# A change to a kernel

A Trainium2 kernel in Tile. Each change is traced through the code before it is run; then its result is given, and at the end why.

## The inputs

From the reference program:

~~~python
D_MODEL = 1024
BATCH = 1
SEQ = 512
DEPTH = 2
CHUNK = 64
N_META = 16
Q_BLOCK = 128
EPS = 1e-6
N_BRANCH = 4
CONV_W = D_MODEL // 4
CONV_K = 3
MLSTM_HEADS = 4
MLSTM_HEAD_DIM = D_MODEL // 16
MLSTM_W = MLSTM_HEADS * MLSTM_HEAD_DIM
S5_GROUP_CH = 16
S5_W = D_MODEL // 4
S5_GROUPS = S5_W // S5_GROUP_CH
S5_STATE = 64
S5_DT_MIN = 1e-3
S5_DT_MAX = 1e-1
S5_C_SCALE = 0.5
MLA_HEADS = 8
MLA_NOPE = 64
MLA_ROPE = 32
MLA_V = 64
MLA_Q_LORA = 3 * D_MODEL // 8
MLA_KV_LORA = D_MODEL // 4
ROPE_THETA = 10000.0
MLA_W = MLA_HEADS * MLA_V
BRANCH_WIDTHS = (CONV_W, MLSTM_W, S5_W, MLA_W)
MIX_W = CONV_W + MLSTM_W + S5_W + MLA_W
D_FF = 4 * D_MODEL
IN_SPLITS = (
    N_BRANCH * D_MODEL,
    CONV_W, CONV_W, CONV_W,
    MLSTM_W, MLSTM_W, MLSTM_W, MLSTM_W,
    MLSTM_HEADS, MLSTM_HEADS,
    S5_W,
    MLA_Q_LORA, MLA_KV_LORA, MLA_ROPE,
)
IN_W = sum(IN_SPLITS)
kernel_name = "chunk_causal_gated_hybrid_encoder"
~~~

The reference program's inputs, by name, type and shape:

~~~text
x: float32 [1, 512, 1024]
meta: float32 [16, 1024]
norm_gains: float32 [2, 4, 1024]
w_in: float32 [2, 1024, 6824]
conv_w: float32 [2, 3, 256]
mlstm_gate_b: float32 [2, 8]
mlstm_norm: float32 [2, 256]
s5_a_re: float32 [2, 16, 64]
s5_a_im: float32 [2, 16, 64]
s5_log_step: float32 [2, 16]
s5_b_re: float32 [2, 16, 64, 16]
s5_b_im: float32 [2, 16, 64, 16]
s5_c_re: float32 [2, 16, 16, 64]
s5_c_im: float32 [2, 16, 16, 64]
s5_d: float32 [2, 256]
s5_glu: float32 [2, 256, 512]
mla_q_norm: float32 [2, 384]
mla_kv_norm: float32 [2, 256]
mla_w_uq: float32 [2, 384, 768]
mla_w_ukv: float32 [2, 256, 1024]
w_branch: float32 [2, 1280, 1024]
w_out: float32 [2, 1024, 1024]
mlp_w1: float32 [2, 1024, 4096]
mlp_w2: float32 [2, 4096, 1024]
~~~

## The kernel

This version passes the check below. Parts that the changes do not touch are left out, as marked.

~~~python
import math
from contextlib import ExitStack
import numpy as np
import concourse.bass as bass
import concourse.tile as tile
from concourse import mybir
from concourse._compat import with_exitstack
F32 = mybir.dt.float32
F32R = mybir.dt.float32r
I32 = mybir.dt.int32
AF = mybir.ActivationFunctionType
ALU = mybir.AluOpType
AX = mybir.AxisListType
DEPTH = 2
D = 1024
META = 16
T = 528
TS = (0, 16, 144, 272, 400, 528)
CUT = 272
HALF = ((0, CUT), (CUT, T))
LAST = ((META, CUT), (CUT, T))
EPS = 1e-6
NEG = -1e30
NC = 132
TWO_PI_1 = 6.28125
TWO_PI_2 = 0.0019353071795864769
MAGIC = 12582912.0
SC = 96 ** -0.5
U_IN = 0
U_UKV = U_IN + 54
U_GLU = U_UKV + 2
U_BR = U_GLU + 1
U_OUT = U_BR + 10
U_W1 = U_OUT + 8
U_W2 = U_W1 + 32
NU = U_W2 + 32
U_UQ = NU
RAW = 3
NHALF = 16
HSZ = 8 * CUT
P_NG, P_CW, P_GB, P_MN = 0, 32, 38, 39
P_ARE, P_AIM, P_LS = 41, 49, 57
P_QN, P_KN, P_DT = 65, 68, 70
NPAR = 78
C_ID, C_TRI, C_MASK, C_BONE = 0, 128, 256, 260
NCST = 262
class Model:
    GRAIN = 16
    def __init__(self):
        self.base, self.seen, self.rings = {}, {}, {}
    def opened(self, t, tag, bufs):
        ring = self.rings.setdefault(tag, [])
        at = 0.0
        if len(ring) >= bufs:
            at = float(self.seen[ring.pop(0)][1].max())
        ring.append(t.name)
        w = math.prod(t.shape[1:])
        self.seen[t.name] = (w, np.full((2, 4, -(-w // self.GRAIN)), at))
    def cells(self, ap):
        m = self.seen.get(ap.name)
        if m is None:
            return None
        dims = [tuple(d) for d in ap.ap]
        p0, f0 = divmod(ap.offset, m[0])
        span = sum((n - 1) * s for s, n in dims[1:])
        g = self.GRAIN
        return m[1][:, p0 // 32:(p0 + dims[0][1] - 1) // 32 + 1, f0 // g:(f0 + span) // g + 1]
    def issue(self, eng, cost, out, ins, lat, fresh=True):
        o, t = self.cells(out), eng.t
        cs = [c for c in map(self.cells, ins) if c is not None]
# ... lines 71 to 80 left out
        self.last = max(self.last, eng.t + lat)
    last = 0.0
class Pool:
    def __init__(self, pool, bufs, model):
        self.pool, self.bufs, self.model = pool, bufs, model
    def tile(self, shape, dtype, tag=None, name=None, bufs=None):
        bufs = bufs or self.bufs
        k = {} if tag is None else {"tag": tag, "bufs": bufs}
        t = self.pool.tile(shape, dtype, name=name, **k)
        self.model.opened(t, tag or name, bufs)
        return t
class Engine:
    def __init__(self, eng, model, cost, note):
        self.eng, self.model, self.cost, self.note, self.t = eng, model, cost, note, 0.0
    def __getattr__(self, name):
        f = getattr(self.eng, name)
        def call(*a, **k):
            out = k.get("out", a[0] if a else None)
            ins = [x for x in a[1:] + tuple(k.values()) if hasattr(x, "offset") and x is not out]
            n = math.prod((k["in_"] if name == "tensor_reduce" else out).shape[1:])
            self.model.issue(self, self.cost(name, n), out, ins, 0.13)
            i = f(*a, **k)
            if self.note:
                self.note(i)
            return i
        return call
class Tensor:
    def __init__(self, eng, model, note):
        self.eng, self.model, self.note, self.t = eng, model, note, 0.0
    def matmul(self, out, lhsT, rhs, start, stop):
        n = math.prod(rhs.shape[1:])
        cost = 0.006 + max(0.21, n / 600.0) if rhs.dtype == F32 else 0.002 + max(0.053, n / 2400.0)
        self.model.issue(self, cost, out, (lhsT, rhs), 0.21, start)
        i = self.eng.matmul(out, lhsT=lhsT, rhs=rhs, start=start, stop=stop)
        if self.note:
            self.note(i)
    def transpose(self, out, in_, identity):
        self.model.issue(self, 0.11, out, (in_, identity), 0.21)
        i = self.eng.transpose(out, in_, identity)
        if self.note:
            self.note(i)
def dve_cost(name, n):
    if name == "reciprocal":
        return 0.07 + 0.0062 * n
    return 0.07 + n * (0.00065 if name in ("tensor_copy", "tensor_scalar") else 0.00104)
def act_cost(name, n):
    return 0.09 + 0.00083 * n
@with_exitstack
def trunk(ctx, tc, xT, wall, wuq, par, s5bc, cst, rot, augq, augk, out, dbg=None):
    nc = tc.nc
    note = getattr(dbg, "note", None)
    model = Model()
    PE = Tensor(nc.tensor, model, note)
    V = Engine(nc.vector, model, dve_cost, note)
    S = Engine(nc.scalar, model, act_cost, note)
    def pool(name, bufs, **k):
        return Pool(ctx.enter_context(tc.tile_pool(name=name, bufs=bufs, **k)), bufs, model)
    cp = pool(name="cp", bufs=1)
    big = pool(name="big", bufs=1)
    wraw = pool(name="wraw", bufs=RAW)
    whi = pool(name="whi", bufs=3)
    wlo = pool(name="wlo", bufs=3)
    tp = pool(name="tp", bufs=2)
    wk = pool(name="wk", bufs=5)
    sm = pool(name="sm", bufs=2)
# ... lines 146 to 148 left out
    dr = ctx.enter_context(tc.tile_pool(name="dr", bufs=1, space=bass.MemoryType.DRAM))
    ctx.enter_context(tc.manual_schedule())
    def mm_t():
        return mmp.tile([128, 512], F32, tag="mm", name="mm")
    def mx_t():
        return mxp.tile([128, 512], F32, tag="mx", name="mx")
    def ac_t():
        return acp.tile([128, 512], F32, tag="ac", name="ac")
    def wk_t():
        return wk.tile([128, T], F32, tag="wk", name="wk")
    def tq():
        return tp.tile([128, CUT], F32, tag="tq", name="tq", bufs=6)
    def gt_t():
        return tp.tile([128, CUT], F32, tag="gt", name="gt", bufs=2)
    def acc_t(n):
        return tp.tile([128, CUT], F32, tag="acc", name="acc", bufs=3)[:, :n]
    free = list(range(NHALF))
    class Half:
        def __init__(self):
            assert free, "no half arena is free"
            self.id = free.pop(0)
            self.t = big.tile([128, HSZ], F32, tag=f"H{self.id}", name=f"H{self.id}")
        def v(self, o, a, n):
            return self.t[:, o:o + a * n].rearrange("p (a n) -> p a n", n=n)
        def free(self):
            free.append(self.id)
    def release(*hs):
        for h in hs:
            for x in (h.hs if hasattr(h, "hs") else [h]):
                x.free()
    class Wide:
        def __init__(self):
            self.hs = [Half(), Half()]
            self.t = [h.v(0, 4, T) for h in self.hs]
        def at(self, m, c0, c1):
            return self.t[m // 4][:, m % 4, c0:c1]
    class Tok:
        def __init__(self):
            self.hs = [Half(), Half()]
            self.t = [h.v(0, 8, b - a) for h, (a, b) in zip(self.hs, HALF)]
        def at(self, m, c0, c1):
            i = c0 // CUT
            return self.t[i][:, m, c0 - HALF[i][0]:c1 - HALF[i][0]]
    def flat(ap):
        return lambda m, c0, c1: ap[:, m, c0:c1]
    def r(ap):
        return ap.bitcast(F32R)
    cs = cp.tile([128, NCST], F32, name="cs")
    pr = cp.tile([128, DEPTH, NPAR], F32, name="pr")
    ones = cp.tile([128, 128], F32, name="ones")
    zeros = cp.tile([4, 1], F32, name="zeros")
    ident = cs[:, C_ID:C_ID + 128]
    tri = cs[:, C_TRI:C_TRI + 128]
    pk = cp.tile([128, T], F32, name="pk")
    hspill = dr.tile([128, 8, T], F32, name="hspill")
    def tt(out, a, b, op):
        V.tensor_tensor(out=out, in0=a, in1=b, op=op)
    def ts(out, a, s1, op0, s2=None, op1=None):
        if op1 is None:
            V.tensor_scalar(out=out, in0=a, scalar1=s1, scalar2=None, op0=op0)
        else:
            V.tensor_scalar(out=out, in0=a, scalar1=s1, scalar2=s2, op0=op0, op1=op1)
    def stt(out, a, s, b, op0, op1):
        V.scalar_tensor_tensor(out=out, in0=a, scalar=s, in1=b, op0=op0, op1=op1)
    def act(out, a, func, **k):
        S.activation(out=out, in_=a, func=func, **k)
    def copy(out, a, scale=1.0):
        act(out, a, AF.Copy, scale=scale)
    def vcopy(out, a):
        V.tensor_copy(out, a)
    def split(hi, lo, x):
        copy(r(hi), x)
        tt(r(lo), x, hi, ALU.subtract)
    def rsqrt(v, n, rows=128):
        y = sm.tile([128, 8], F32, tag="rs_y", name="rs_y", bufs=4)[:rows, :n]
        t = sm.tile([128, 8], F32, tag="rs_t", name="rs_t")[:rows, :n]
        ts(y.bitcast(I32), v.bitcast(I32), 1, ALU.logical_shift_right)
        ts(y.bitcast(I32), y.bitcast(I32), -1.0, ALU.mult, float(0x5F3759DF), ALU.add)
        for _ in range(3):
            tt(t, y, y, ALU.mult)
            stt(t, t, -0.5, v, ALU.mult, ALU.mult)
            stt(y, t, 1.5, y, ALU.add, ALU.mult)
        return y
    def exp_exact(out, x, shape):
        def w(tag):
            t = sm.tile([128, 20], F32, tag=tag, name=tag, bufs=1)
            return t[:, :math.prod(shape)].rearrange("p (a b) -> p a b", b=shape[1])
        xc, k, q, p2 = w("ex_x"), w("ex_k"), w("ex_q"), w("ex_p")
        ts(xc, x, -87.0, ALU.max, 88.0, ALU.min)
        ts(k, xc, 1.4426950408889634, ALU.mult, MAGIC, ALU.add)
        ts(k, k, MAGIC, ALU.subtract)
        stt(xc, k, -0.693145751953125, xc, ALU.mult, ALU.add)
        stt(xc, k, -1.42860677e-06, xc, ALU.mult, ALU.add)
        ts(q, xc, 1.0 / 5040, ALU.mult)
        for f in (720.0, 120.0, 24.0, 6.0, 2.0, 1.0):
            stt(q, q, 1.0 / f, xc, ALU.add, ALU.mult)
        ts(p2.bitcast(I32), k, 127.0, ALU.add, 8388608.0, ALU.mult)
        stt(out, q, 1.0, p2, ALU.add, ALU.mult)
    def chunks_of(n):
        return [(0, 0), (128, 0)] + ([(n - 128, 384 - n)] if n > 256 else [])
    def col_sums(acc, n):
        ps = mx_t()
        ch = chunks_of(n)
        for i, (o, _) in enumerate(ch):
            PE.matmul(ps[:, i:i + 1], lhsT=acc[:, o:o + 128], rhs=ones[:, 0:1], start=True, stop=True)
        return ps[:, :len(ch)]
    def rows_of(y, n):
        dg = tq()
        pb = mx_t()
        for i, (o, skip) in enumerate(chunks_of(n)):
            a, b = o + skip, o + 128
            ts(dg[:, a:b], ident[:, skip:], y[:, i:i + 1], ALU.mult)
        for i, (o, skip) in enumerate(chunks_of(n)):
            a, b = o + skip, o + 128
            PE.matmul(pb[:, a:b], lhsT=ones, rhs=dg[:, a:b], start=True, stop=True)
        return pb[:, :n]
    def sumsq(acc, src, first, scale=1.0):
        if first:
            act(acc, src, AF.Square, scale=scale)
        else:
            sq = tq()[:, :acc.shape[1]]
            act(sq, src, AF.Square, scale=scale)
            tt(acc, acc, sq, ALU.add)
    def rnorm(acc, n, inv):
        ps = col_sums(acc, n)
        m = ps.shape[1]
        v = sm.tile([128, 4], F32, tag="cn_v", name="cn_v")[:, :m]
        ts(v, ps, inv, ALU.mult, EPS, ALU.add)
        return rsqrt(v, m)
    def prod(ps, terms, first=True, fin=True):
        n = len(terms)
        for i, (wh, wl, xh, xl) in enumerate(terms):
            PE.matmul(ps, lhsT=wh, rhs=xh, start=(first and i == 0), stop=False)
            PE.matmul(ps, lhsT=wh, rhs=xl, start=False, stop=False)
            PE.matmul(ps, lhsT=wl, rhs=xh, start=False, stop=(fin and i == n - 1))
    def terms(w, off, nk, xh, xl, c0, c1):
        hi, lo = w
        return [(hi[:, off + k * 128:off + k * 128 + 128], lo[:, off + k * 128:off + k * 128 + 128],
                 r(xh(k, c0, c1)), r(xl(k, c0, c1))) for k in range(nk)]
    gens = []
    SLACK = 2.5
    def spawn(g):
        e = [g, 0.0]
        gens.append(e)
        return e
    def step(e):
        model.last = PE.t
        try:
            x = next(e[0])
            e[1] = {0: PE.t, "w": PE.t + 0.01}.get(x, max(V.t, S.t) + 0.3)
        except StopIteration:
            gens.remove(e)
    def tick():
        while True:
            ran = False
            for e in list(gens):
                if e in gens and e[1] <= PE.t and max(V.t, S.t) < PE.t + SLACK:
                    step(e)
                    ran = True
            if not ran:
                return
    def drain(*es):
        while any(e in gens for e in es):
            PE.t = max(PE.t, min(e[1] for e in es if e in gens))
            for e in es:
                if e in gens:
                    step(e)
            for e in list(gens):
                if e not in es and e[1] <= PE.t:
                    step(e)
    order, extra = [], {}
    for l in range(DEPTH):
        def br(b, u):
            return sum([[U_IN + 22 + b * 8 + m] + ([u + m // 4] if m % 4 == 0 else []) for m in range(8)], [])
# ... lines 323 to 331 left out
    ptr = [0, 0, 0]
    def load():
        if ptr[0] < len(order):
            l_, u = order[ptr[0]]
            ap, n = (wuq[l_, u - U_UQ], 768) if u >= U_UQ else (wall[l_, u], 1024)
            raw = wraw.tile([128, 1024], F32, tag="raw", name="raw")
            nc.sync.dma_start(out=raw[:, :n], in_=ap)
            raws[ptr[0]] = (raw, n)
            ptr[0] += 1
    def cut():
        raw, n = raws.pop(ptr[1])
        key = order[ptr[1]]
        if key in extra:
            hi, lo = extra.pop(key)
        else:
            hi = whi.tile([128, 1024], F32R, tag="hi", name="hi")
            lo = wlo.tile([128, 1024], F32R, tag="lo", name="lo")
        copy(hi[:, :n], raw[:, :n])
        tt(lo[:, :n], raw[:, :n], hi[:, :n].bitcast(F32), ALU.subtract)
        units[ptr[1]] = (hi, lo)
        ptr[1] += 1
        load()
    def W(l_, u):
        assert order[ptr[2]] == (l_, u), (order[ptr[2]], l_, u)
        while ptr[1] <= min(ptr[2] + 1, len(order) - 1):
            cut()
        ptr[2] += 1
        return units.pop(ptr[2] - 1)
    def place(keys):
        hs = []
        for i in range(0, len(keys), 2):
            a, b = Half(), Half()
            hs += [a, b]
            for j, key in enumerate(keys[i:i + 2]):
                extra[key] = (r(a.t[:, j * 1024:j * 1024 + 1024]), r(b.t[:, j * 1024:j * 1024 + 1024]))
        return hs
    def gain(l, gi, m):
        return pr[:, l, P_NG + gi * 8 + m:P_NG + gi * 8 + m + 1]
    def scaled(l, gi, m, h, XH, XL, c0, c1):
        a, hi = h.at(m, c0, c1), XH.at(m, c0, c1)
        copy(r(hi), a, scale=gain(l, gi, m))
        stt(r(XL.at(m, c0, c1)), a, gain(l, gi, m), hi, ALU.mult, ALU.subtract)
    def stat_cols(h, c0, c1):
        acc = acc_t(c1 - c0)
        for m in range(8):
            sumsq(acc, h.at(m, c0, c1), m == 0)
            if m % 2:
                yield 0
        yield
        y = rnorm(acc, c1 - c0, 1.0 / D)
        yield
        return y
    def stat_rows(h, c0, c1, R):
        y = yield from stat_cols(h, c0, c1)
        copy(R[:, c0:c1], rows_of(y, c1 - c0))
    def stat_keep(h, c0, c1, keep):
        y = yield from stat_cols(h, c0, c1)
        vcopy(keep[:, :y.shape[1]], y)
    def chain(l, gi, h, y, acc, c0, c1, keep=None, nxt=None, then=None, store=False):
        n = c1 - c0
        if keep is None:
            rr = rnorm(acc, n, 1.0 / D)
        else:
            ps = col_sums(acc, n)
            m = ps.shape[1]
            q = sm.tile([128, 4], F32, tag="ch_q", name="ch_q")[:, :m]
            v = sm.tile([128, 4], F32, tag="ch_v", name="ch_v")[:, :m]
            tt(q, keep[:, :m], keep[:, :m], ALU.mult)
            stt(v, ps, 1.0 / D, q, ALU.mult, ALU.mult)
            tt(v, v, q, ALU.mult)
            ts(v, v, EPS, ALU.add)
            rr = rsqrt(v, m)
            tt(rr, rr, q, ALU.mult)
        yield
        P = rows_of(rr, n)
        yield 0
        for m in range(8):
            t = tq()[:, :n]
            a = h.at(m, c0, c1)
            stt(t, y.at(m, c0, c1), gain(l, gi, m), P, ALU.mult, ALU.mult)
            tt(a, a, t, ALU.add)
            if nxt:
                scaled(nxt[0], nxt[1], m, h, nxt[2], nxt[3], c0, c1)
            if store:
                nc.sync.dma_start(out=out[:, m, c0 - META:c1 - META], in_=a)
            yield 0
        if then:
            yield from then
    def conv(l, c, u, cb, yh, yl):
        yield
        y = wk_t()
        def cw(k):
            return pr[:, l, P_CW + c * 3 + k:P_CW + c * 3 + k + 1]
        ts(y, u[:, 0:T], cw(0), ALU.mult)
        stt(y, u[:, 1:T + 1], cw(1), y, ALU.mult, ALU.add)
        stt(y, u[:, 2:T + 2], cw(2), y, ALU.mult, ALU.add)
        tt(y, y, cb, ALU.mult)
        split(yh[:, c], yl[:, c], y)
        if dbg and l == 0:
            dbg(f"conv{c}", y)
    def s20(tag):
        return sm.tile([128, 5, 4], F32, tag=tag, name=tag, bufs=1)
    def spread(col, nq, nqt):
        rl = tq()[0:nq, :128 * nqt]
        vcopy(rl.rearrange("p (t d) -> p t d", d=64), col.unsqueeze(2).to_broadcast([nq, 2 * nqt, 64]))
        pb = mx_t()
        for t in range(nqt):
            PE.matmul(pb[:, t * 128:t * 128 + nq], lhsT=rl[:, t * 128:t * 128 + 128],
                      rhs=ident[0:nq, 0:nq], start=True, stop=True)
        return pb
    def mlstm(l, last, qk, vo, ym_h, ym_l, ready):
# ... lines 443 to 458 left out
        V.reciprocal(out=z, in_=z)
# ... lines 460 to 469 left out
        for hi_, (c0, c1) in enumerate(HALF):
# ... lines 471 to 480 left out
        V.tensor_tensor_scan(out=Mr, data0=zeros.to_broadcast([4, T]), data1=Gr, initial=0.0,
                             op0=ALU.add, op1=ALU.max)
# ... lines 483 to 519 left out
        def tail(num, den, q0, q1, p):
# ... lines 521 to 523 left out
            ab = sm.tile([128, 8], F32, tag="m_ab", name="m_ab")[0:nq, :2 * nqt]
            dc = sm.tile([128, 8], F32, tag="m_dc", name="m_dc")[0:nq, :2 * nqt]
# ... lines 526 to 537 left out
            for s0, n, h1 in parts:
# ... lines 539 to 545 left out
                for t in range(nt):
                    PE.matmul(pc[0:nq, t * 2:t * 2 + 2], lhsT=sq[:, t * 128:t * 128 + nq],
                              rhs=cs[:, C_BONE:C_BONE + 2], start=True, stop=True)
                v = sm.tile([128, 4], F32, tag="m_v", name="m_v")[0:nq, :2 * nt]
                ts(v, pc[0:nq, :2 * nt], 1.0 / 64, ALU.mult, EPS, ALU.add)
                rr = rsqrt(v, 2 * nt, nq)
                pb2 = spread(rr, nq, nt)
                y = tq()[:, :n]
                stt(y, h1, pr[:, l, P_MN + p:P_MN + p + 1], pb2[:, :n], ALU.mult, ALU.mult)
                split(ym_h[:, p, s0:s0 + n], ym_l[:, p, s0:s0 + n], y)
                if dbg and l == 0 and s0 == 272:
# ... lines 557 to 581 left out
        for st in steps:
# ... lines 583 to 595 left out
            for i in range(2):
# ... lines 597 to 600 left out
                if s0 == k0:
                    o = min(128, n)
                    if kt == 0:
                        md = tp.tile([16, 16], F32, tag="md", name="md")
# ... lines 605 to 617 left out
        while any(t in gens for t in tails):
# ... lines 619 to 621 left out
    def s5_params():
        def p16(nm):
            sp[nm] = cp.tile([128, DEPTH, 8], F32, name=f"s5_{nm}")
            return sp[nm]
        dt, mag, th, k, co, si, t1, t2 = (p16(x) for x in ("dt", "mag", "th", "k", "co", "si", "t1", "t2"))
        are, aim = pr[:, :, P_ARE:P_ARE + 8], pr[:, :, P_AIM:P_AIM + 8]
# ... lines 628 to 642 left out
        lre = sp["lre"] = cp.tile([128, 4, DEPTH, 8], F32, name="s5_lre")
        lim = sp["lim"] = cp.tile([128, 4, DEPTH, 8], F32, name="s5_lim")
        rre = sp["rre"] = cp.tile([128, 3, DEPTH, 8], F32, name="s5_rre")
        rim = sp["rim"] = cp.tile([128, 3, DEPTH, 8], F32, name="s5_rim")
        def cmul(ore, oim, are, aim, bre, bim):
            tt(t1, are, bre, ALU.mult)
            tt(t2, aim, bim, ALU.mult)
            tt(ore, t1, t2, ALU.subtract)
            tt(t1, are, bim, ALU.mult)
            tt(t2, aim, bre, ALU.mult)
            tt(oim, t1, t2, ALU.add)
# ... lines 654 to 666 left out
        V.reciprocal(out=den, in_=den)
# ... lines 668 to 682 left out
    def a3(t, o, a, n):
        return t[:, o:o + a * n].rearrange("p (a n) -> p a n", n=n)
    def s5_group(l, gp, u4, yt, ready, fill):
        p0 = gp * 4
        while len(free) < 4:
            yield "w"
        hs = [Half() for _ in range(4)]
        A1, A2, B1, B2 = (h.t for h in hs)
# ... lines 691 to 704 left out
        def p16(o):
            return a3(bc, o, 4, 16)
        def kq(t, o, k):
            return t[:, o:o + k * 64].rearrange("p (k a n) -> p k a n", a=4, n=16)
        def lam(t, k):
            return t[:, 0:k, l, p0:p0 + 4].unsqueeze(3).to_broadcast([128, k, 4, 16])
        def cm(ore, oim, are, aim, lre, lim, t1, t2):
            tt(t1, are, lre, ALU.mult)
            tt(t2, aim, lim, ALU.mult)
            tt(ore, t1, t2, ALU.subtract)
            tt(t1, are, lim, ALU.mult)
            tt(t2, aim, lre, ALU.mult)
            tt(oim, t1, t2, ALU.add)
# ... lines 718 to 833 left out
    def s5(l, su, yt, hsu, out_hl, ready):
        if l == 0:
            yield from s5_params()
        while not free:
            yield "w"
        hu = Half()
        u4 = a3(hu.t, 0, 8, NC)
        u4g = u4.rearrange("p (g a) c -> p g a c", g=2)
        def fill():
            for tau in range(4):
                for a in range(4):
                    src = su[32 * a:32 * a + 32].rearrange("p g (c t) -> p g c t", t=4)[:, :, :, tau]
                    f = copy if a % 2 else vcopy
                    f(u4g[32 * tau:32 * tau + 32, :, a, :], src)
                yield 0
        for gp in range(2):
            yield from s5_group(l, gp, u4, yt, ready, fill)
        release(hu)
        if dbg and l == 0:
            dbg("s5y", yt[:, 0])
        while not free:
            yield "w"
        h = Half()
        yh, yl = h.v(0, 2, T), h.v(2 * T, 2, T)
        for m in range(2):
            split(yh[:, m], yl[:, m], yt[:, m])
            yield 0
        release(hsu)
        out_hl.append((h, yh, yl))
    def lora_norm(l, raw, his, los, gcol, inv, halves):
        for c0, c1 in halves:
            acc = acc_t(c1 - c0)
            for i, t in enumerate(raw):
                sumsq(acc, t[:, c0:c1], i == 0)
            yield
            R = rows_of(rnorm(acc, c1 - c0, inv), c1 - c0)
            for i, t in enumerate(raw):
                xn = tq()[:, :c1 - c0]
                stt(xn, t[:, c0:c1], pr[:, l, gcol + i:gcol + i + 1], R, ALU.mult, ALU.mult)
                split(his[:, i, c0:c1], los[:, i, c0:c1], xn)
            yield
    def rope(src, p0, np_, c0, c1, cosT, sinT):
        n = c1 - c0
        sw, t1 = tq()[p0:p0 + np_, :n], tq()[p0:p0 + np_, :n]
        V.stream_shuffle(sw, src, mask=list(range(16, 32)) + list(range(16)))
        tt(t1, src, cosT[p0:p0 + np_, c0:c1], ALU.mult)
        tt(sw, sw, sinT[p0:p0 + np_, c0:c1], ALU.mult)
        return t1, sw
    def mla_attn(last, q3, k3_, vv, yq_h, yq_l):
        steps = [(p, j) for p in range(4) for j in range(1 if last else 0, 5)]
        ot = [None]
        def scores(p, j):
# ... lines 886 to 897 left out
            mxv = sm.tile([128, 4], F32, tag="a_mx", name="a_mx")[0:nq]
# ... lines 899 to 905 left out
            sums = sm.tile([128, 4], F32, tag="a_sm", name="a_sm")[0:nq]
# ... lines 907 to 919 left out
        def flip(p, j, Ps):
            nq = TS[j + 1] - TS[j]
            ptm = mx_t()
            tm = tp.tile([16, 256], F32, tag="tm", name="tm").rearrange("p (i n) -> p i n", n=128)
# ... lines 924 to 959 left out
        for st in steps + [None, None]:
# ... lines 961 to 963 left out
            yield
            a = scores(*st) if st is not None else None
            yield
    nc.sync.dma_start(out=pr, in_=par)
    h3 = Wide()
    load()
    for c0, c1 in HALF:
        for m in range(8):
            nc.sync.dma_start(out=h3.at(m, c0, c1), in_=xT[:, m, c0:c1])
        if c0 == 0:
            nc.sync.dma_start(out=cs, in_=cst)
            for _ in range(RAW - 1):
                load()
    V.memset(ones, 1.0)
    V.memset(zeros, 0.0)
    XH, XL = Tok(), Tok()
    R = tp.tile([128, T], F32, tag="R", name="R", bufs=1)
    stats = []
    for c0, c1 in HALF:
        for m in range(8):
            scaled(0, 0, m, h3, XH, XL, c0, c1)
        stats.append(spawn(stat_rows(h3, c0, c1, R)))
    keep = [cp.tile([128, 4], F32, name=f"keep{i}") for i in range(2)]
    chains = []
    for l in range(DEPTH):
        last = l == DEPTH - 1
        QH = LAST if last else HALF
        xh, xl = XH.at, XL.at
        pend = []
        def flush(n):
            while len(pend) > n or (pend and stats[pend[0][0]] not in gens):
                c, f = pend.pop(0)
                drain(stats[c])
                f()
        first = [15, 16] + list(range(15))
        LAG = 6
        lagh = place([(l, U_IN + first[j]) for j in range(3, LAG + 1)])
# ... lines 1001 to 1005 left out
        def take(lst):
            if not lst:
                lst.append(Half())
            return lst[0]
        def evac(i, ps, c0, c1):
            n = c1 - c0
            Rr = R[:, c0:c1]
            if i >= 15:
                tt(su[:, i - 15, c0:c1], ps, Rr, ALU.mult)
            elif i == 0:
                tt(pk[:, c0:c1], ps, Rr, ALU.mult)
                ts(pk[:, c0:c1], pk[:, c0:c1], pr[:, l, P_GB:P_GB + 1], ALU.add)
            elif i <= 4:
                d = take(hq).v(0, 4, T)[:, i - 1, c0:c1]
                if i <= 2:
                    tt(d, ps, Rr, ALU.mult)
                else:
                    stt(d, ps, 0.125, Rr, ALU.mult, ALU.mult)
            elif i <= 8:
                d = take(hvo).v(0, 4, T)[:, i - 5, c0:c1]
                tt(d, ps, Rr, ALU.mult)
                if i > 6:
                    act(d, d, AF.Tanh, scale=0.5)
                    ts(d, d, 0.5, ALU.mult, 0.5, ALU.add)
            else:
                c, k = (i - 9) // 3, (i - 9) % 3
                cc, cb = (take(hct).v(0, 4, T)[:, 2 * c + x, c0:c1] for x in range(2))
                u = take(hcu).v(0, 2, T + 2)
                if i == 9 and c0 == 0:
                    V.memset(u[:, :, 0:2], 0.0)
                if k == 0:
                    tt(cc, ps, Rr, ALU.mult)
                    tt(cc, cc, Rr, ALU.mult)
                elif k == 1:
                    tt(u[:, c, 2 + c0:2 + c1], ps, cc, ALU.mult)
                else:
                    tt(cb, ps, Rr, ALU.mult)
            done[i] += 1
        def unit(w, i, c):
            c0, c1 = HALF[c]
            ps = mm_t()[:, :c1 - c0]
            prod(ps, terms(w, 0, 8, xh, xl, c0, c1))
            pend.append((c, lambda: evac(i, ps, c0, c1)))
            flush(2)
            tick()
        s5_out = []
        e_s5 = spawn(s5(l, su, yt, hsu, s5_out, lambda: done[15] == 2 and done[16] == 2))
        hym = None
        ws = []
        for j in range(LAG):
            ws.append(W(l, U_IN + first[j]))
            unit(ws[j], first[j], 0)
        if l:
            drain(chain_b)
        for j in range(LAG):
            unit(ws[j], first[j], 1)
        e_cv, e_ml = [], None
        for j in range(LAG, 17):
# ... lines 1064 to 1066 left out
            if j == LAG:
                flush(0)
                release(*lagh)
                if l:
                    release(*chains)
                    for i in range(2):
                        nc.sync.dma_start(out=hspill[:, 4 * i:4 * i + 4], in_=h3.t[i])
                release(h3)
            if first[j] == 8:
                flush(0)
# ... lines 1077 to 1091 left out
        def gate(w, dst_of):
            for i, (c0, c1) in enumerate(QH):
                ps = mm_t()[:, :c1 - c0]
                prod(ps, terms(w, 0, 8, xh, xl, c0, c1))
                g = dst_of(i)
                tt(g, ps, R[:, c0:c1], ALU.mult)
                act(g, g, AF.Tanh, scale=0.5)
                tick()
# ... lines 1100 to 1151 left out
        raw = [wk_t() for _ in range(5)]
# ... lines 1153 to 1192 left out
        for c0, c1 in HALF:
# ... lines 1194 to 1207 left out
        hi, lo = W(l, U_UKV + 1)
# ... lines 1209 to 1232 left out
        h3 = Wide()
        for i in range(2):
            nc.sync.dma_start(out=h3.t[i], in_=(hspill if l else xT)[:, 4 * i:4 * i + 4])
        MH, ML = Tok(), Tok()
        for c0, c1 in QH:
            for m in range(8):
                split(MH.at(m, c0, c1), ML.at(m, c0, c1), mg.at(m, c0, c1))
        release(mg)
        Y = Wide()
        accs = [acc_t(c1 - c0) for c0, c1 in QH]
        lagh = place([(l, U_OUT + m) for m in range(4, 8)])
        def outp(m, c, w):
            c0, c1 = QH[c]
            ps = mm_t()[:, :c1 - c0]
            prod(ps, terms(w, 0, 8, MH.at, ML.at, c0, c1))
            copy(Y.at(m, c0, c1), ps, scale=0.5)
            sumsq(accs[c], ps, m == 0, scale=0.5)
            tick()
        XH, XL = Tok(), Tok()
        xh, xl = XH.at, XL.at
        def to_mlp(c):
            c0, c1 = QH[c]
            return chain(l, 1, h3, Y, accs[c], c0, c1, nxt=(l, 2, XH, XL),
                         then=stat_keep(h3, c0, c1, keep[c]))
        ws = []
        for m in range(8):
            ws.append(W(l, U_OUT + m))
            outp(m, 0, ws[m])
            if m < 4:
                outp(m, 1, ws[m])
        ea = spawn(to_mlp(0))
        for m in range(4, 8):
            outp(m, 1, ws[m])
        drain(ea)
        release(MH, ML, *lagh)
        eb = spawn(to_mlp(1))
        hid = [(Tok(), Tok())]
        lagh = place([(l, U_W1 + m) for m in range(3, LAG + 1)])
        def up(m, c, w):
            c0, c1 = QH[c]
            n = c1 - c0
            ps = mm_t()[:, :n]
            prod(ps, terms(w, 0, 8, xh, xl, c0, c1))
            hh, hl = hid[m % 16 // 8]
            t = gt_t()[:, :n]
            act(t, ps, AF.Relu)
            hi = hh.at(m % 8, c0, c1)
            act(r(hi), t, AF.Square)
            tt(t, t, t, ALU.mult)
            tt(r(hl.at(m % 8, c0, c1)), t, hi, ALU.subtract)
            tick()
        ws = []
        for m in range(LAG):
            ws.append(W(l, U_W1 + m))
            up(m, 0, ws[m])
        drain(eb)
        for m in range(LAG):
            up(m, 1, ws[m])
        for m in range(LAG, 16):
            w = W(l, U_W1 + m)
            if m == 8:
                release(Y, *lagh)
# ... lines 1295 to 1297 left out
        FF = Wide()
        def down(d, m, c, w, first=True, fin=True, ps=None):
            c0, c1 = QH[c]
            n = c1 - c0
            ps = ps if ps is not None else mm_t()[:, :n]
            for kg in range(2):
                prod(ps, terms(w[kg], 0, 8, hid[kg][0].at, hid[kg][1].at, c0, c1), kg == 0, kg == 1)
            a = FF.at(m, c0, c1)
            if d == 0:
                copy(a, ps)
            else:
                tt(a, ps, a, ALU.add)
                sumsq(accs[c], a, m == 0)
            tick()
# ... lines 1312 to 1320 left out
        lagh = place([(l, U_W2 + 16 + u) for u in range(12, 16)])
        accs = [acc_t(c1 - c0) for c0, c1 in QH]
        ws = []
        for m in range(8):
            ws.append([W(l, U_W2 + 16 + m * 2 + kg) for kg in range(2)])
            down(1, m, 0, ws[m])
            if m < 5:
                down(1, m, 1, ws[m])
        for hh in hid:
            for t in hh:
                t.hs[0].free()
        if not last:
            XH, XL = Tok(), Tok()
            xh, xl = XH.at, XL.at
            R = tp.tile([128, T], F32, tag="R", name="R", bufs=1)
            def to_next(c):
                c0, c1 = QH[c]
                return chain(l, 3, h3, FF, accs[c], c0, c1, keep=keep[c], nxt=(l + 1, 0, XH, XL))
        else:
            def to_next(c):
                c0, c1 = QH[c]
                return chain(l, 3, h3, FF, accs[c], c0, c1, keep=keep[c], store=True)
        ea = spawn(to_next(0))
        for m in range(5, 8):
            down(1, m, 1, ws[m])
        for hh in hid:
            for t in hh:
                t.hs[1].free()
        release(*lagh)
        drain(ea)
        eb = spawn(to_next(1))
        if last:
            drain(eb)
        else:
            chains = [FF]
            stats = [spawn(stat_rows(h3, c0, c1, R)) for c0, c1 in QH[:1]]
            def second():
                while eb in gens:
                    yield "w"
                yield from stat_rows(h3, *QH[1], R)
            stats.append(spawn(second()))
            chain_b = eb
def pack(i):
    f = np.float32
    xm = np.concatenate([i["meta"], i["x"][0]], axis=0)
# ... lines 1366 to 1368 left out
    L = w_in.shape[0]
    z = lambda *s: np.zeros(s, f)
    g0, c0, m0, mi0, mf0, su0, cq0, kv0, kr0 = 0, 4096, 4864, 5888, 5892, 5896, 6152, 6536, 6792
# ... lines 1372 to 1378 left out
    def units(w, km, mt):
        return w.reshape(L, km, 128, mt, 128).transpose(0, 3, 2, 1, 4).reshape(L, mt, 128, km * 128)
    def group(u, n):
        L_, m, p, c = u.shape
        return u.reshape(L_, m // n, n, p, c).transpose(0, 1, 3, 2, 4).reshape(L_, m // n, p, n * c)
# ... lines 1384 to 1398 left out
    def fm(v, n):
        return v.reshape(L, n, 128).transpose(2, 0, 1)
    def gp(v):
        return v.reshape(L, 8, 2, 64).transpose(2, 3, 0, 1).reshape(128, L, 8)
    def gph(v):
        return v.reshape(L, 2, 4, 2, 64, 16).transpose(0, 1, 3, 4, 2, 5).reshape(L, 2, 128, 64)
# ... lines 1405 to 1419 left out
    inv = (np.float32(10000.0) ** (-np.arange(0, 32, 2, dtype=f) / f(32))).astype(f)
    ang = np.arange(T, dtype=f)[:, None] * inv[None, :]
    cos, sin = np.cos(ang).astype(f).T, np.sin(ang).astype(f).T
    a["rot"] = np.stack([np.tile(np.concatenate([cos, cos]), (4, 1)),
                         np.tile(np.concatenate([-sin, sin]), (4, 1))])
# ... lines 1425 to 1437 left out
_INS = ("xT", "wall", "wuq", "par", "s5bc", "cst", "rot", "augq", "augk")
def kernel(**inputs):
# ... lines 1440 to 1444 left out
    for name in _INS:
        a = np.ascontiguousarray(packed[name])
        arrays[f"in_{name}"] = a
        args.append(nc.dram_tensor(f"in_{name}", a.shape, mybir.dt.from_np(a.dtype), kind="ExternalInput").ap())
    args.append(nc.dram_tensor("out_y", (128, 8, 512), F32, kind="ExternalOutput").ap())
# ... lines 1450 to 1455 left out
~~~

## The check

Each version is built for the chip and then run in the instruction-level simulator with its race detector on. The run must end, and the outputs must be finite and agree with the reference within bounds. A version can fail by a data race, a semaphore race, a deadlock, NaN or inf, wrong values, a read of memory that it has not written, or a refusal by the build. The simulator fills memory that was never written with NaN and refuses most reads of bytes that still belong to an earlier tile. Tile gives a tile its slot at its first write; tiles of one tag take their slots in the order in which the code first writes them, while other ready work may be reordered; a deadlock over slots is found when the kernel is built. The race detector takes semaphore waits and drains, with what follows from them, as order. Queue order serves between TensorE's matmuls and transposes, except in the row-tile case below; on another engine it does not order a compute instruction's write after an earlier compute instruction's read, whatever the distance. It also counts as data races, when nothing orders them, two engines on one PSUM bank and 32-partition quadrant, reads included; two matmuls from different row tiles of one tiling mode into one bank and quadrant; and two Pool instructions in which different Q7 cores both read or both write the same 16 partitions, the cores being counted from each operand's start partition. A wait on an engine's compute instruction covers its earlier compute instructions. Most reads of SBUF or PSUM bytes last written under another tensor's name are refused, padding included.

## Change 1, to the kernel above

~~~diff
--- before.py
+++ after.py
@@ -221,13 +221,17 @@
         tt(r(lo), x, hi, ALU.subtract)
     def rsqrt(v, n, rows=128):
         y = sm.tile([128, 8], F32, tag="rs_y", name="rs_y", bufs=4)[:rows, :n]
-        t = sm.tile([128, 8], F32, tag="rs_t", name="rs_t")[:rows, :n]
+        t = sm.tile([128, 8], F32, tag="rs_t", name="rs_t", bufs=4)[:rows, :n]
         ts(y.bitcast(I32), v.bitcast(I32), 1, ALU.logical_shift_right)
         ts(y.bitcast(I32), y.bitcast(I32), -1.0, ALU.mult, float(0x5F3759DF), ALU.add)
+        yield 0
         for _ in range(3):
             tt(t, y, y, ALU.mult)
+            yield 0
             stt(t, t, -0.5, v, ALU.mult, ALU.mult)
+            yield 0
             stt(y, t, 1.5, y, ALU.add, ALU.mult)
+            yield 0
         return y
     def exp_exact(out, x, shape):
         def w(tag):
@@ -272,15 +276,28 @@
     def rnorm(acc, n, inv):
         ps = col_sums(acc, n)
         m = ps.shape[1]
-        v = sm.tile([128, 4], F32, tag="cn_v", name="cn_v")[:, :m]
+        v = sm.tile([128, 4], F32, tag="cn_v", name="cn_v", bufs=4)[:, :m]
         ts(v, ps, inv, ALU.mult, EPS, ALU.add)
-        return rsqrt(v, m)
+        return (yield from rsqrt(v, m))
     def prod(ps, terms, first=True, fin=True):
         n = len(terms)
-        for i, (wh, wl, xh, xl) in enumerate(terms):
-            PE.matmul(ps, lhsT=wh, rhs=xh, start=(first and i == 0), stop=False)
-            PE.matmul(ps, lhsT=wh, rhs=xl, start=False, stop=False)
-            PE.matmul(ps, lhsT=wl, rhs=xh, start=False, stop=(fin and i == n - 1))
+        for i, t in enumerate(terms):
+            triple(ps, t, first and i == 0, fin and i == n - 1)
+            if i % 4 == 3:
+                tick()
+    def triple(ps, term, first, fin):
+        wh, wl, xh, xl = term
+        PE.matmul(ps, lhsT=wh, rhs=xh, start=first, stop=False)
+        PE.matmul(ps, lhsT=wh, rhs=xl, start=False, stop=False)
+        PE.matmul(ps, lhsT=wl, rhs=xh, start=False, stop=fin)
+    def sweep(pss, ws, xh, xl, c0, c1):
+        ts_ = [terms(w, 0, 8, xh, xl, c0, c1) for w in ws]
+        for k in range(8):
+            for ps, t in zip(pss, ts_):
+                triple(ps, t[k], k == 0, k == 7)
+            tick()
+    def banks(n):
+        return [mm_t()[:, :n] for _ in range(3)] + [ac_t()[:, :n]]
     def terms(w, off, nk, xh, xl, c0, c1):
         hi, lo = w
         return [(hi[:, off + k * 128:off + k * 128 + 128], lo[:, off + k * 128:off + k * 128 + 128],
@@ -295,7 +312,7 @@
         model.last = PE.t
         try:
             x = next(e[0])
-            e[1] = {0: PE.t, "w": PE.t + 0.01}.get(x, max(V.t, S.t) + 0.3)
+            e[1] = {0: PE.t, "w": PE.t + 0.01}.get(x, model.last)
         except StopIteration:
             gens.remove(e)
     def tick():
@@ -308,7 +325,10 @@
             if not ran:
                 return
     def drain(*es):
+        spins = 0
         while any(e in gens for e in es):
+            spins += 1
+            assert spins < 100000, "side work is stuck"
             PE.t = max(PE.t, min(e[1] for e in es if e in gens))
             for e in es:
                 if e in gens:
@@ -357,6 +377,8 @@
             cut()
         ptr[2] += 1
         return units.pop(ptr[2] - 1)
+    def ahead():
+        cut()
     def place(keys):
         hs = []
         for i in range(0, len(keys), 2):
@@ -371,26 +393,26 @@
         a, hi = h.at(m, c0, c1), XH.at(m, c0, c1)
         copy(r(hi), a, scale=gain(l, gi, m))
         stt(r(XL.at(m, c0, c1)), a, gain(l, gi, m), hi, ALU.mult, ALU.subtract)
-    def stat_cols(h, c0, c1):
+    def squares(h, c0, c1):
         acc = acc_t(c1 - c0)
         for m in range(8):
             sumsq(acc, h.at(m, c0, c1), m == 0)
             if m % 2:
                 yield 0
         yield
-        y = rnorm(acc, c1 - c0, 1.0 / D)
+        return acc
+    def stat_rows(acc, c0, c1, R):
+        y = yield from rnorm(acc, c1 - c0, 1.0 / D)
         yield
-        return y
-    def stat_rows(h, c0, c1, R):
-        y = yield from stat_cols(h, c0, c1)
         copy(R[:, c0:c1], rows_of(y, c1 - c0))
     def stat_keep(h, c0, c1, keep):
-        y = yield from stat_cols(h, c0, c1)
+        acc = yield from squares(h, c0, c1)
+        y = yield from rnorm(acc, c1 - c0, 1.0 / D)
         vcopy(keep[:, :y.shape[1]], y)
-    def chain(l, gi, h, y, acc, c0, c1, keep=None, nxt=None, then=None, store=False):
+    def chain(l, gi, h, y, acc, c0, c1, keep=None, nxt=None, stat=False, store=False, then=None):
         n = c1 - c0
         if keep is None:
-            rr = rnorm(acc, n, 1.0 / D)
+            rr = yield from rnorm(acc, n, 1.0 / D)
         else:
             ps = col_sums(acc, n)
             m = ps.shape[1]
@@ -398,25 +420,41 @@
             v = sm.tile([128, 4], F32, tag="ch_v", name="ch_v")[:, :m]
             tt(q, keep[:, :m], keep[:, :m], ALU.mult)
             stt(v, ps, 1.0 / D, q, ALU.mult, ALU.mult)
+            yield 0
             tt(v, v, q, ALU.mult)
+            yield 0
             ts(v, v, EPS, ALU.add)
-            rr = rsqrt(v, m)
+            yield 0
+            rr = yield from rsqrt(v, m)
             tt(rr, rr, q, ALU.mult)
         yield
         P = rows_of(rr, n)
         yield 0
-        for m in range(8):
-            t = tq()[:, :n]
-            a = h.at(m, c0, c1)
-            stt(t, y.at(m, c0, c1), gain(l, gi, m), P, ALU.mult, ALU.mult)
-            tt(a, a, t, ALU.add)
-            if nxt:
-                scaled(nxt[0], nxt[1], m, h, nxt[2], nxt[3], c0, c1)
-            if store:
-                nc.sync.dma_start(out=out[:, m, c0 - META:c1 - META], in_=a)
+        new = acc_t(n) if stat else None
+        held = {}
+        for m in range(10):
+            if m < 8:
+                held[m] = tq()[:, :n]
+                stt(held[m], y.at(m, c0, c1), gain(l, gi, m), P, ALU.mult, ALU.mult)
+            if 0 < m < 9:
+                a = h.at(m - 1, c0, c1)
+                tt(a, a, held.pop(m - 1), ALU.add)
+                if nxt:
+                    copy(r(nxt[2].at(m - 1, c0, c1)), a, scale=gain(nxt[0], nxt[1], m - 1))
+                if stat:
+                    if m > 1:
+                        held["s"] = tq()[:, :n]
+                    act(held["s"] if m > 1 else new, a, AF.Square)
+                if store:
+                    nc.sync.dma_start(out=out[:, m - 1, c0 - META:c1 - META], in_=a)
+            if m > 1 and nxt:
+                stt(r(nxt[3].at(m - 2, c0, c1)), h.at(m - 2, c0, c1), gain(nxt[0], nxt[1], m - 2),
+                    nxt[2].at(m - 2, c0, c1), ALU.mult, ALU.subtract)
+            if 1 < m < 9 and stat:
+                tt(new, new, held["s"], ALU.add)
             yield 0
         if then:
-            yield from then
+            then(new)
     def conv(l, c, u, cb, yh, yl):
         yield
         y = wk_t()
@@ -548,7 +586,7 @@
                               rhs=cs[:, C_BONE:C_BONE + 2], start=True, stop=True)
                 v = sm.tile([128, 4], F32, tag="m_v", name="m_v")[0:nq, :2 * nt]
                 ts(v, pc[0:nq, :2 * nt], 1.0 / 64, ALU.mult, EPS, ALU.add)
-                rr = rsqrt(v, 2 * nt, nq)
+                rr = yield from rsqrt(v, 2 * nt, nq)
                 pb2 = spread(rr, nq, nt)
                 y = tq()[:, :n]
                 stt(y, h1, pr[:, l, P_MN + p:P_MN + p + 1], pb2[:, :n], ALU.mult, ALU.mult)
@@ -684,7 +722,7 @@
         return t[:, o:o + a * n].rearrange("p (a n) -> p a n", n=n)
     def s5_group(l, gp, u4, yt, ready, fill):
         p0 = gp * 4
-        while len(free) < 4:
+        while len(free) < (4 if gp else 7):
             yield "w"
         hs = [Half() for _ in range(4)]
         A1, A2, B1, B2 = (h.t for h in hs)
@@ -866,7 +904,7 @@
             for i, t in enumerate(raw):
                 sumsq(acc, t[:, c0:c1], i == 0)
             yield
-            R = rows_of(rnorm(acc, c1 - c0, inv), c1 - c0)
+            R = rows_of((yield from rnorm(acc, c1 - c0, inv)), c1 - c0)
             for i, t in enumerate(raw):
                 xn = tq()[:, :c1 - c0]
                 stt(xn, t[:, c0:c1], pr[:, l, gcol + i:gcol + i + 1], R, ALU.mult, ALU.mult)
@@ -966,33 +1004,40 @@
             yield
     nc.sync.dma_start(out=pr, in_=par)
     h3 = Wide()
-    load()
-    for c0, c1 in HALF:
+    for c, (c0, c1) in enumerate(HALF):
         for m in range(8):
             nc.sync.dma_start(out=h3.at(m, c0, c1), in_=xT[:, m, c0:c1])
-        if c0 == 0:
+            if m % 4 == 0 and not c:
+                load()
+        if not c:
+            load()
             nc.sync.dma_start(out=cs, in_=cst)
-            for _ in range(RAW - 1):
-                load()
     V.memset(ones, 1.0)
     V.memset(zeros, 0.0)
     XH, XL = Tok(), Tok()
-    R = tp.tile([128, T], F32, tag="R", name="R", bufs=1)
-    stats = []
-    for c0, c1 in HALF:
+    keep = [cp.tile([128, 4], F32, name=f"keep{i}") for i in range(2)]
+    stats = [None, None]
+    def rows_then(c, c0, c1):
+        def then(acc):
+            stats[c] = spawn(stat_rows(acc, c0, c1, R))
+        return then
+    def start(c, c0, c1):
         for m in range(8):
             scaled(0, 0, m, h3, XH, XL, c0, c1)
-        stats.append(spawn(stat_rows(h3, c0, c1, R)))
-    keep = [cp.tile([128, 4], F32, name=f"keep{i}") for i in range(2)]
-    chains = []
+            yield 0
+        acc = yield from squares(h3, c0, c1)
+        stats[c] = spawn(stat_rows(acc, c0, c1, R))
+    R = tp.tile([128, T], F32, tag="R", name="R", bufs=1)
+    chains = [spawn(start(c, *HALF[c])) for c in range(2)]
     for l in range(DEPTH):
         last = l == DEPTH - 1
         QH = LAST if last else HALF
         xh, xl = XH.at, XL.at
         pend = []
         def flush(n):
-            while len(pend) > n or (pend and stats[pend[0][0]] not in gens):
+            while len(pend) > n or (pend and stats[pend[0][0]] and stats[pend[0][0]] not in gens):
                 c, f = pend.pop(0)
+                drain(chains[c])
                 drain(stats[c])
                 f()
         first = [15, 16] + list(range(15))
@@ -1048,16 +1093,24 @@
             pend.append((c, lambda: evac(i, ps, c0, c1)))
             flush(2)
             tick()
+        def begin(c):
+            c0, c1 = HALF[c]
+            drain(chains[c])
+            pss = banks(c1 - c0)
+            sweep(pss, ws, xh, xl, c0, c1)
+            for j in range(4):
+                pend.append((c, lambda j=j: evac(first[j], pss[j], c0, c1)))
+            flush(4 if c == 0 else 0)
         s5_out = []
         e_s5 = spawn(s5(l, su, yt, hsu, s5_out, lambda: done[15] == 2 and done[16] == 2))
         hym = None
-        ws = []
-        for j in range(LAG):
+        ws = [W(l, U_IN + first[j]) for j in range(4)]
+        begin(0)
+        for j in range(4, LAG):
             ws.append(W(l, U_IN + first[j]))
             unit(ws[j], first[j], 0)
-        if l:
-            drain(chain_b)
-        for j in range(LAG):
+        begin(1)
+        for j in range(4, LAG):
             unit(ws[j], first[j], 1)
         e_cv, e_ml = [], None
         for j in range(LAG, 17):
@@ -1068,7 +1121,7 @@
                 flush(0)
                 release(*lagh)
                 if l:
-                    release(*chains)
+                    release(FF)
                     for i in range(2):
                         nc.sync.dma_start(out=hspill[:, 4 * i:4 * i + 4], in_=h3.t[i])
                 release(h3)
@@ -1240,7 +1293,7 @@
         release(mg)
         Y = Wide()
         accs = [acc_t(c1 - c0) for c0, c1 in QH]
-        lagh = place([(l, U_OUT + m) for m in range(4, 8)])
+        lagh = place([(l, U_OUT + m) for m in range(5, 8)])
         def outp(m, c, w):
             c0, c1 = QH[c]
             ps = mm_t()[:, :c1 - c0]
@@ -1252,41 +1305,53 @@
         xh, xl = XH.at, XL.at
         def to_mlp(c):
             c0, c1 = QH[c]
-            return chain(l, 1, h3, Y, accs[c], c0, c1, nxt=(l, 2, XH, XL),
-                         then=stat_keep(h3, c0, c1, keep[c]))
+            return chain(l, 1, h3, Y, accs[c], c0, c1, nxt=(l, 2, XH, XL))
         ws = []
         for m in range(8):
             ws.append(W(l, U_OUT + m))
             outp(m, 0, ws[m])
-            if m < 4:
+            if m < 5:
                 outp(m, 1, ws[m])
         ea = spawn(to_mlp(0))
-        for m in range(4, 8):
+        for m in range(5, 8):
+            ahead()
             outp(m, 1, ws[m])
-        drain(ea)
         release(MH, ML, *lagh)
         eb = spawn(to_mlp(1))
         hid = [(Tok(), Tok())]
         lagh = place([(l, U_W1 + m) for m in range(3, LAG + 1)])
         def up(m, c, w):
             c0, c1 = QH[c]
-            n = c1 - c0
-            ps = mm_t()[:, :n]
+            ps = mm_t()[:, :c1 - c0]
             prod(ps, terms(w, 0, 8, xh, xl, c0, c1))
+            relu2(m, c, ps)
+            tick()
+        def relu2(m, c, ps):
+            c0, c1 = QH[c]
             hh, hl = hid[m % 16 // 8]
-            t = gt_t()[:, :n]
+            t = gt_t()[:, :c1 - c0]
             act(t, ps, AF.Relu)
             hi = hh.at(m % 8, c0, c1)
             act(r(hi), t, AF.Square)
             tt(t, t, t, ALU.mult)
             tt(r(hl.at(m % 8, c0, c1)), t, hi, ALU.subtract)
-            tick()
-        ws = []
-        for m in range(LAG):
+        def begin_up(c):
+            c0, c1 = QH[c]
+            pss = banks(c1 - c0)
+            sweep(pss, ws, xh, xl, c0, c1)
+            for m in range(4):
+                relu2(m, c, pss[m])
+        ws = [W(l, U_W1 + m) for m in range(4)]
+        drain(ea)
+        spawn(stat_keep(h3, *QH[0], keep[0]))
+        begin_up(0)
+        for m in range(4, LAG):
             ws.append(W(l, U_W1 + m))
             up(m, 0, ws[m])
         drain(eb)
-        for m in range(LAG):
+        spawn(stat_keep(h3, *QH[1], keep[1]))
+        begin_up(1)
+        for m in range(4, LAG):
             up(m, 1, ws[m])
         for m in range(LAG, 16):
             w = W(l, U_W1 + m)
@@ -1324,7 +1389,7 @@
         for m in range(8):
             ws.append([W(l, U_W2 + 16 + m * 2 + kg) for kg in range(2)])
             down(1, m, 0, ws[m])
-            if m < 5:
+            if m < 6:
                 down(1, m, 1, ws[m])
         for hh in hid:
             for t in hh:
@@ -1333,33 +1398,28 @@
             XH, XL = Tok(), Tok()
             xh, xl = XH.at, XL.at
             R = tp.tile([128, T], F32, tag="R", name="R", bufs=1)
+            stats = [None, None]
             def to_next(c):
                 c0, c1 = QH[c]
-                return chain(l, 3, h3, FF, accs[c], c0, c1, keep=keep[c], nxt=(l + 1, 0, XH, XL))
+                return chain(l, 3, h3, FF, accs[c], c0, c1, keep=keep[c], nxt=(l + 1, 0, XH, XL),
+                             stat=True, then=rows_then(c, c0, c1))
         else:
             def to_next(c):
                 c0, c1 = QH[c]
                 return chain(l, 3, h3, FF, accs[c], c0, c1, keep=keep[c], store=True)
-        ea = spawn(to_next(0))
-        for m in range(5, 8):
+        chains = [spawn(to_next(0))]
+        for m in range(6, 8):
+            if not last:
+                ahead()
             down(1, m, 1, ws[m])
         for hh in hid:
             for t in hh:
                 t.hs[1].free()
         release(*lagh)
-        drain(ea)
-        eb = spawn(to_next(1))
-        if last:
-            drain(eb)
-        else:
-            chains = [FF]
-            stats = [spawn(stat_rows(h3, c0, c1, R)) for c0, c1 in QH[:1]]
-            def second():
-                while eb in gens:
-                    yield "w"
-                yield from stat_rows(h3, *QH[1], R)
-            stats.append(spawn(second()))
-            chain_b = eb
+        if not last:
+            ahead()
+        chains.append(spawn(to_next(1)))
+    drain(*chains)
 def pack(i):
     f = np.float32
     xm = np.concatenate([i["meta"], i["x"][0]], axis=0)
~~~

### Trace

1. The diff in order.
- `rsqrt` becomes a generator; tag `rs_t` goes from 2 to 4 slots, and `rs_y` keeps 4. `rnorm` becomes a generator; `cn_v` goes to 4 slots.
- `prod` calls new `triple` and `tick()` every fourth term. `sweep` does four units k by k; `banks` takes three `mm` tiles and one `ac` tile.
- `step` sets the wake time to `model.last`; `drain` gets a spin limit.
- `ahead()` is one bare `cut()`: one more tile of tags `raw`, `hi` and `lo`, or a pair out of `extra`.
- `stat_cols` is split into `squares`, `stat_rows` and `stat_keep`; `chain` is pipelined over 10 trips with `held`, optional `new`, and `then`.
- `tail` and `lora_norm` use `yield from`; the `s5_group` gate becomes 7 free halves for group 0.
- The prologue moves its loads; `start` and `rows_then` are new; `flush` also drains the chain; `begin` sweeps four units.
- The out projection places keys 5..7, does both halves for m < 5, and calls `ahead()` for m = 5, 6, 7. `begin_up` and `relu2` are new.
- The second down pass does m < 6 for both halves, and calls `ahead()` twice in the loop and once after it when not last.

2. `rsqrt` as a generator: does a printed caller still use the return value directly? `rnorm`, `chain`, the mLSTM `tail` and `lora_norm` all have `yield from`. `while any(t in gens for t in tails)` shows that `tail` is run as a generator. Part of `tail` and other bodies are left out, so callers there cannot be seen. The slots live across yields are `rs_y`, `rs_t` and `cn_v`, four each; the printed use has at most two statistic chains plus a few others. Nothing overflows in printed lines.

3. Prologue. Are there still three raw loads before the first `cut`? With c = 0, m = 0 gives one and m = 4 gives two; `if not c: load()` gives three. RAW is 3, so `raws` holds 0, 1, 2 and the three slots are full. `cs` is loaded before its first reader by data dependency. This closes.

4. `chain`, slots of `tq` (6). Trip m = 0 takes `held[0]`. Trip 1 takes `held[1]`, consumes `held[0]`, and squares into `new`. Trip 4 takes `held[4]`, uses `held[3]`, takes `held["s"]`, writes the low part for index 2, then adds `s`. Trip 8 takes no new product, consumes `held[7]`, and adds the last square; trip 9 writes the low part for index 7. One tile lives across a yield and at most three within a trip, so two chains need four. All eight squares enter `new` (index 0 directly, 1..7 by trips 2..8). This closes at `held.pop(m - 1)`.

5. `begin(0)` leaves four pending banks under `flush(4)`. Can `unit(ws[4])` then ask for an `mm` tile that is still held? The second condition of `flush` evacuates once `stats[0]` is finished. The sweep is 96 matmuls of about 0.115 in the model, about 11 us, with eight ticks; `stat_rows` is some fifteen small operations, so by the model it ends within the sweep and all four evacuate. The bank count of `mm` is in the lines left out (146 to 148), so this stays a possibility at most.

6. Weight slots at layer entry, l = 0. `place` covers indices 3..6. `W` of index 0 cuts 0 and 1, `W` of 3 cuts 4. Indices 0, 1, 2 take the three `hi` slots; 3, 4, 5, 6 take halves. Index 7 is cut at j = 6, after both halves of index 0 have been multiplied. This closes, and it shows why index 3 must be in `extra`: `whi` and `wlo` have `bufs=3`, and units 0..2 remain needed until the second half.

7. Out projection, the same count. `W` runs `while ptr[1] <= min(ptr[2] + 1, ...)`, so taking unit k cuts through k + 1. OUT 0..4 go to rotating slots; OUT 5, 6, 7 go to `extra`. At `W(l, U_OUT + 7)` the unit cut is W1 0: no `W` call comes between OUT 7 and W1 0, and the assert in `W` fixes the order to that. W1 0 is not in `extra`, so it takes the slot of OUT 2, already used for both halves because m < 5.

8. Next, `for m in range(5, 8): ahead()`. At m = 5 the cut is W1 1, in the slot of OUT 3. At m = 6 it is W1 2, in the slot of OUT 4. Both are free by then, since OUT 4 did both halves. At m = 7 it is W1 3. Is `(l, U_W1 + 3)` in `extra` at that time? The line `lagh = place([(l, U_W1 + m) for m in range(3, LAG + 1)])` stands after the loop. So `key in extra` is false and `cut` executes `hi = whi.tile(...)` and `lo = wlo.tile(...)`. This is the fourth live tile of each tag, over W1 0, 1, 2 with three slots.

9. When can W1 0 be released? `ws = [W(l, U_W1 + m) for m in range(4)]` fetches the pairs; `begin_up(0)` and `begin_up(1)` both sweep `ws`. The slot of W1 0 is free only after the last read in `begin_up(1)`. But in `begin_up(0)` `sweep` issues, for k = 0, units 0, 1, 2, 3 into four banks, then k = 1. The fourth product reads `hi` of W1 3, whose first write `copy(hi[:, :n], raw[:, :n])` waits for that slot. The cycle is: W1 3's write waits for W1 0's release; that release waits for `begin_up(1)`; TensorE reaches those matmuls only past `begin_up(0)`, which needs W1 3.

10. Could reordering of ready work open the cycle? The reads of W1 0 in half 1 come behind the half 0 matmuls on W1 3 in TensorE's order, which the kernel's `tc.manual_schedule()` keeps as written. Even with scheduler freedom, W1 4 needs a raw slot, and in the order as written half 1 of `eb` needs ScalarE work that is issued after the blocked copy. Also the sweep for half 1 reuses the `mm` banks of half 0 in tag order, and bank 3's `ac` tile cannot finish without W1 3. So no legal order seems to free the slot.

11. The second site. In the last down pass of layer 0, `W` of the last W2 unit cuts input unit 0; the calls at m = 6 and 7 cut 1 and 2; the call after `release(*lagh)` cuts index 3, before the next layer's `place([... range(3, LAG + 1)])`. `begin(0)` and `begin(1)` of layer 1 need indices 0..3 together. This is the same cycle, later.

12. Remaining places. `acc` has three slots: `accs` two plus `new(0)`; `new(1)` takes the slot of `accs[0]`, whose column sums come earlier. `release(MH, ML, *lagh)` without `drain(ea)` only reuses names after issued reads, which Tile orders. The half count of `place` with three keys is still four. `then(new)` spawns a generator safely.

13. Weighing. The weight slot cycle in layer 0 rests on printed constants: three slots, four live units, `place` after the third `ahead()`. It is independent of timing and precedes any wrong result. The forecast is a deadlock over slots of `whi`/`wlo`, found at the build; the unseen `mm` count could only add another of that kind.

Verdict before the run: it deadlocks (chance of passing: 4 in 100).

### Result

The version deadlocked.

~~~text
DeadlockException: Deadlock detected!
Tile hi_7498 (needed by I-7500, InstActivation from kernel.py::102) is waiting for a slot of tag 'hi' (without tag= or offset=, a tile's tag is its name) of pool 'whi' (bufs=3); all of that tag's slots are held by hi_7350, hi_7385, hi_7463.
Tile raw_7502 (needed by I-7503, InstDMACopy from kernel.py::358) is waiting for a slot of tag 'raw' (without tag= or offset=, a tile's tag is its name) of pool 'wraw' (bufs=3); all of that tag's slots are held by raw_7354, raw_7389, raw_7467.
If the tiles on a line above must be live at the same time, raise bufs= for their tag or give some of them another tag.
  line 1510, in kernel: with tile.TileContext(nc) as tc:
~~~

## Trying a fix

Steps 8 and 9 found this fault, and step 11 its twin. `hi_7498` is W1 3, while `hi_7350`, `hi_7385` and `hi_7463` are W1 0 to 2. `raw_7502` is only the refill behind that cut. Each fourth cut must follow its `place`.

~~~diff
--- before.py
+++ after.py
@@ -1044,4 +1044,6 @@
         LAG = 6
         lagh = place([(l, U_IN + first[j]) for j in range(3, LAG + 1)])
+        if l:
+            ahead()
         hsu = Half()
         su, yt = hsu.v(0, 2, T), hsu.v(2 * T, 2, T)
@@ -1315,5 +1317,6 @@
         ea = spawn(to_mlp(0))
         for m in range(5, 8):
-            ahead()
+            if m < 7:
+                ahead()
             outp(m, 1, ws[m])
         release(MH, ML, *lagh)
@@ -1321,4 +1324,5 @@
         hid = [(Tok(), Tok())]
         lagh = place([(l, U_W1 + m) for m in range(3, LAG + 1)])
+        ahead()
         def up(m, c, w):
             c0, c1 = QH[c]
@@ -1417,6 +1421,4 @@
                 t.hs[1].free()
         release(*lagh)
-        if not last:
-            ahead()
         chains.append(spawn(to_next(1)))
     drain(*chains)
~~~

At both sites index 3 now finds its pair in `extra`, so only indices 0 to 2 hold rotating slots and no half is added. The halves it writes were last read by matmuls already issued. The remaining risk is hidden behind the first fault: in layer 1 `flush(4)` may leave four banks pending if `stats[0]` is unfinished, and two chains hold `mx` tiles together. Both counts rest on left-out lines, so passing is likely, not certain. Chance of passing: 82 in 100.

The patched version passed the check.

The pass bears out that the cut of W1 3 belongs behind its `place`, and shows that the risks the forecast guessed at from left-out lines did not show; the patched version was not run on a chip. The patch cures the fault for the check and keeps all the prefetches. W1 3 is cut one product later, so that overlap with the product of OUT 7 is given up. The input-unit move was not tested alone.

## Why change 1 failed

The rule that decides it, that a tag holds at most `bufs` live tiles, comes from the message and the check's text. What protected these lines before was that units were cut only from `W`, which stops one unit past the one it hands out. Both placements stand before the `W` calls that cut their units, so a unit meant for `extra` was never cut early.

On a chip. The build stops while the instructions are being ordered, so no program exists and nothing reaches a chip.

The trace in hindsight. The forecast was right, by the right cause. Steps 8 and 9 decided it.

False: step 10, "W1 4 needs a raw slot". The prologue loads three units and each cut loads the unit three further on, so W1 4's raw tile already holds a slot; the waiting one is W1 6's. Step 10 does not need that clause: its first argument, TensorE's order as written under `tc.manual_schedule()`, stands. Its bank reuse rests on the left-out `mm` count, as step 5 said of its own doubt.

Also false: step 2's list of the slots live across yields. `ch_q` and `ch_v` in `chain` and `m_v` in `tail` are now live across yields too, with the two slots of `sm` and not four. The patched version keeps those lines and passes, so this is not the fault.

The failing run settles the slot cycle of step 9 and says nothing of step 11's second site, since the build stopped before it. The patched version moves that call too, so its pass does not show that the site would have failed. Step 5's doubt did not come true: `flush(4)` is unchanged and the patched version passes.

To carry over. When a prefetch is added beside a lookahead already in place, count the tiles of each tag live at the farthest prefetch against `bufs`. Check also that any extra placement meant for that unit is registered before the prefetch cuts it.
